# A change to a kernel

A Trainium2 kernel in raw Bass. Each change is traced through the code before it is run; then its result is given, and at the end why.

## The inputs

From the reference program:

~~~python
D_MODEL = 1024
BATCH = 1
SEQ = 256
DEPTH = 2
Q_BLOCK = 128
A_HEADS = 4
A_DH = 64
A_DV = 2 * A_DH
B_HEADS = 8
B_DH = 64
B_PATTERNS = ((128, 1), (512, 4), (2048, 16))
C_HEADS = 8
C_Q_RANK = 384
C_KV_RANK = 256
C_NOPE = 64
C_ROPE = 32
C_DV = 64
ROPE_THETA = 10000.0
N_BRANCHES = 3
BRANCH_WIDTH = A_HEADS * A_DV
MEM_TOKENS = 256
X_HEADS = 4
X_DH = 64
N_GROUPS = 4
EXPERTS_PER_GROUP = 8
N_EXPERTS = N_GROUPS * EXPERTS_PER_GROUP
TOP_K = 2
D_EXPERT = 512
EXPERT_BLOCK = 128
NORM_EPS = 1e-6
COL_SIZES = (A_HEADS * 2 * A_DH, A_HEADS * 2 * A_DH, A_HEADS * A_DV,
             B_HEADS * B_DH, B_HEADS * B_DH, B_HEADS * B_DH,
             C_Q_RANK, C_KV_RANK, C_ROPE, N_BRANCHES * D_MODEL)
IN_COLS = sum(COL_SIZES)
kernel_name = 'hybrid_gated_encoder_block'
_drawn_inputs = setup_inputs
def setup_inputs(seed: int = 0) -> dict:
    key = jax.random.key(seed)
    ks = jax.random.split(key, 32)
    f32 = jnp.float32
    def nrm(k, shape, scale):
        return jax.random.normal(k, shape, f32) * scale
    def gain(k, shape):
        return 1.0 + 0.05 * jax.random.normal(k, shape, f32)
    L, D = DEPTH, D_MODEL
    return {
        'x': nrm(ks[0], (BATCH, SEQ, D), 1.0),
        'mem': nrm(ks[1], (BATCH, MEM_TOKENS, D), 1.0),
        'positions': jnp.broadcast_to(jnp.arange(SEQ, dtype=jnp.int32), (BATCH, SEQ)),
        'mix_norm_g': gain(ks[2], (L, D)),
        'w_in': nrm(ks[3], (L, D, IN_COLS), D ** -0.5),
        'diff_lambda': nrm(ks[4], (L, 4, A_DH), 0.1),
        'diff_subln_g': gain(ks[5], (L, A_DV)),
        'mla_q_norm_g': gain(ks[6], (L, C_Q_RANK)),
        'w_uq': nrm(ks[7], (L, C_Q_RANK, C_HEADS * (C_NOPE + C_ROPE)), C_Q_RANK ** -0.5),
        'mla_kv_norm_g': gain(ks[8], (L, C_KV_RANK)),
        'w_ukv': nrm(ks[9], (L, C_KV_RANK, C_HEADS * (C_NOPE + C_DV)), C_KV_RANK ** -0.5),
        'w_branch': nrm(ks[10], (L, N_BRANCHES, BRANCH_WIDTH, D), BRANCH_WIDTH ** -0.5),
        'w_out': nrm(ks[11], (L, D, D), D ** -0.5),
        'cross_norm_g': gain(ks[12], (L, D)),
        'mem_norm_g': gain(ks[13], (L, D)),
        'w_xq': nrm(ks[14], (L, D, X_HEADS * X_DH), D ** -0.5),
        'w_xkv': nrm(ks[15], (L, D, 2 * X_HEADS * X_DH), D ** -0.5),
        'w_xo': nrm(ks[16], (L, X_HEADS * X_DH, D), (X_HEADS * X_DH) ** -0.5),
        'ffn_norm_g': gain(ks[17], (L, D)),
        'w_group': nrm(ks[18], (L, D, N_GROUPS), D ** -0.5),
        'b_group': nrm(ks[19], (L, N_GROUPS), 0.01),
        'w_router': nrm(ks[20], (L, D, N_EXPERTS), D ** -0.5),
        'b_router': nrm(ks[21], (L, N_EXPERTS), 0.01),
        'w1': nrm(ks[22], (L, N_EXPERTS, D, D_EXPERT), D ** -0.5),
        'w3': nrm(ks[23], (L, N_EXPERTS, D, D_EXPERT), D ** -0.5),
        'w2': nrm(ks[24], (L, N_EXPERTS, D_EXPERT, D), D_EXPERT ** -0.5),
        'final_norm_g': gain(ks[25], (D,)),
    }
def setup_inputs(seed=0):
    import zlib
    import numpy as np
    out = dict(_drawn_inputs(seed))
    spreads = {}
    factors = {'mla_q_norm_g': 3.007, 'mla_kv_norm_g': 2.775, 'cross_norm_g': 3.116, 'b_router': 2.749}
    for name, (base, spread) in spreads.items():
        noise = np.random.default_rng([zlib.crc32(name.encode()), seed]).standard_normal(out[name].shape)
        drawn = base * np.exp(spread * noise) if base else spread * noise
        out[name] = __import__('jax').numpy.asarray(drawn.astype(out[name].dtype))
    for name, factor in factors.items():
        out[name] = (out[name] * factor).astype(out[name].dtype)
    return out
~~~

## The kernel

This version passes the check below. Parts that the changes do not touch are left out, as marked.

~~~python
import math
from contextlib import ExitStack
import concourse.bass as bass
from concourse import mybir
F32 = mybir.dt.float32
I32 = mybir.dt.int32
U32 = mybir.dt.uint32
ALU = mybir.AluOpType
ACT = mybir.ActivationFunctionType
AX_X = mybir.AxisListType.X
P = 128
DEPTH, D, SEQ = 2, 1024, 256
KD = D // P
TT = SEQ // P
A_HEADS, A_DH, A_DV = 4, 64, 128
B_HEADS, B_DH = 8, 64
B_PATTERNS = ((128, 1), (512, 4), (2048, 16))
C_HEADS, C_NOPE, C_ROPE, C_DV = 8, 64, 32, 64
C_Q_RANK, C_KV_RANK = 384, 256
C_DH = C_NOPE + C_ROPE
ROPE_THETA = 10000.0
X_HEADS, X_DH = 4, 64
N_BRANCHES, WIDTH = 3, 512
N_GROUPS, PER_GROUP, N_EXPERTS, D_EXPERT = 4, 8, 32, 512
EPS = 1e-6
TWO_PI = (6.28125, 0.0019350051879882812, 3.0199159795e-07)
NORM_BANKS = (3, 4, 6, 7)
SUM_BANKS = (0, 1, 2, 5)
CROSS_BANKS = (0, 1, 3, 4)
END_BANKS = (5, 2, 0, 1)
ROW_BANKS = (5, 1)
TURN_BANKS = {(1, 0): ((3, 0), (4, 0), (6, 0), (7, 0)), (1, 1): ((0, 0), (2, 0), (0, 2), (2, 2)),
              (2, 0): ((6, 0), (7, 0), (0, 0), (5, 0)), (2, 1): ((1, 0), (7, 2), (0, 2), (5, 2))}
SETUP_ANGLES = 24
ROUTE_STEPS = 24
GROUP_COLS = 8
ROOT_STEPS, HALF_ROOT_STEPS = 10, 12
ROOT_START = 0x5F3759DF
FAR = -1e30
RING = 12
SLOT = 2048
CAP = 32
QUAD = 4
QUADS = N_EXPERTS // QUAD
PASSES = SEQ // CAP
NPB = 3
ROWS_IN, ROWS_OUT = SLOT // D_EXPERT, SLOT // D
CHECK = 4
MEM_SQUARES, MEM_ROOT, MEM_TURN, MEM_KEYS, MEM_VALUES = 2, 3, 5, 6, 7
OFF_AQ, OFF_AK, OFF_AV = 0, 512, 1024
OFF_BQ, OFF_BK, OFF_BV = 1536, 2048, 2560
OFF_CQ, OFF_CKR, OFF_GATE = 3072, 3712, 3744
C_ID, C_BEFORE, C_ONES, C_IOTA, C_GID, C_INV, C_LAM = 0, 128, 256, 384, 417, 449, 450
C_STRIP = 456
STRIP = SEQ + P
C_TURN = C_STRIP + B_HEADS * STRIP
N_CONST = C_TURN + 3 * P
def slopes(n):
    return [2.0 ** (-8.0 * i / n) for i in range(1, n + 1)]
def lam_init(layer):
    return 0.8 - 0.6 * math.exp(-0.3 * layer)
def shape_constants():
    import numpy as np
    c = np.zeros((P, N_CONST), np.float32)
    r = np.arange(P)
    c[:, C_ID:C_ID + P] = r[:, None] == r[None, :]
    c[:, C_BEFORE:C_BEFORE + P] = r[:, None] < r[None, :]
    c[:, C_ONES:C_ONES + P] = 1.0
    half, e = C_ROPE // 2, r % C_ROPE
    same = e[:, None] == e[None, :]
    swap = 1.0 * (e[:, None] == e[None, :] - half) - 1.0 * (e[:, None] == e[None, :] + half)
    strip = r[:, None] // C_ROPE == r[None, :] // C_ROPE
    c[:, C_TURN:] = np.concatenate([same, swap, swap * strip], axis=1)
    c[:, C_IOTA:C_IOTA + N_EXPERTS + 1] = np.arange(N_EXPERTS + 1)
    c[:, C_GID:C_GID + N_EXPERTS] = np.arange(N_EXPERTS) // PER_GROUP
    inv = np.float32(ROPE_THETA) ** (-np.arange(0, C_ROPE, 2, dtype=np.float32) / np.float32(C_ROPE))
    c[:, C_INV] = np.concatenate([inv, inv])[e]
    for layer in range(DEPTH):
        c[:, C_LAM + layer] = lam_init(layer)
        c[:, C_LAM + DEPTH + layer] = 1.0 - lam_init(layer)
    dist = np.abs(np.arange(STRIP)[None, :] - P - r[:, None])
    times = sum((dist % dil == 0) & (dist <= win // (2 * dil) * dil) for win, dil in B_PATTERNS)
    many = np.where(times > 0, np.log(np.maximum(times, 1)), FAR)
    for h, s in enumerate(slopes(B_HEADS)):
        c[:, C_STRIP + h * STRIP:C_STRIP + (h + 1) * STRIP] = many - s * dist
# ... lines 86 to 91 stand in the diff
EARLY_DOUBLES = ("aq", "ak", "av", "bq", "bk", "bv")
AQ, AK, AV, BQ, BK, BV = range(6)
GATES = [(_pair, _n) for _pair in range(4) for _n in range(N_BRANCHES)]
GATE_DOUBLES = [(2 * _i, 2 * _i + 1) for _i in range(6)]
T_BRANCH = {}
def gate_col(g):
    return OFF_GATE + GATES[g][1] * D + GATES[g][0] * 256
def add_double(low, high):
    DOUBLES.append(len(TURNS))
    TURNS.extend([("in", low), ("in", high), ("sums", 0), ("sums", 1)])
def add_gates(n):
    add_double(*[gate_col(g) for g in GATE_DOUBLES[n]])
def add_branches(pair):
    for n in range(N_BRANCHES):
        T_BRANCH[pair, n] = len(TURNS) + n // 2
    TURNS.extend([("branch01", pair), ("branch2", pair)])
for _at in (OFF_AQ, OFF_AK, OFF_AV, OFF_BQ, OFF_BK):
    add_double(_at, _at + 256)
T_C = len(TURNS)
TURNS += [("in", OFF_CQ), ("in", OFF_CQ + 256), ("in_last", 3584)]
add_double(OFF_BV, OFF_BV + 256)
T_UQ = len(TURNS)
TURNS += [("uq", 0), ("uq", 384), ("ukv", 0)]
add_gates(0)
add_gates(1)
add_branches(0)
add_gates(2)
add_branches(1)
add_gates(3)
add_gates(4)
add_branches(2)
add_gates(5)
add_branches(3)
ND = len(DOUBLES)
NE = len(EARLY_DOUBLES)
DOUBLE_BANKS = [(0, 2, 1), (5, 3, 5), (2, 4, 2), (6, 7, 6), (0, 1, 0), (1, 0, 1),
                (0, 1, 0), (1, 0, 1), (5, 6, 5), (2, 3, 2), (4, 5, 4), (7, 2, 7)]
# ... lines 129 to 139 stand in the diff
TURNS += [("out", (_half, _kg)) for _half in range(2) for _kg in range(2)]
EXTRA = 10
AHEAD = [KD + i for i in range(7)] + [2 * KD, 2 * KD + 1, KD - 1]
AGAIN, AGAIN_AT = [KD - 2, KD - 1], [4, 5]
EMPTY = -(len(TURNS) - EXTRA - len(AGAIN)) % RING
Q_BASE = len(TURNS) - EXTRA - len(AGAIN)
PER_QUAD = 2 * KD + 2 * (D_EXPERT // P)
PER_LAYER = Q_BASE + QUADS * PER_QUAD + EMPTY
assert PER_QUAD % RING == 0 and PER_LAYER % RING == 0
CUT = len(TURNS) + RING
CUT_COLS = ((0, 512, 1), (512, 1024, 2), (1024, 2048, QUAD))
JOBS = [(n, T_C + i, 1, e) for i, (n, e) in enumerate([("c0", "dve"), ("c1", "dve"), ("c2", "dve")])]
JOBS += [("kr", None, 0, "dve"), ("cs", None, 0, "act"),
         ("cq0", T_UQ, 0, "act"), ("cqr", T_UQ, 1, "act"), ("cq1", T_UQ + 1, 1, "act"),
         ("ck0", T_UQ + 2, 0, "act"), ("cr", None, 0, "dve"), ("ck1", T_UQ + 2, 0, "dve"),
         ("as0", None, 0, "act"), ("as1", None, 0, "act"),
         ("cv0", T_UQ + 2, 0, "dve"), ("cv1", T_UQ + 2, 1, "dve")]
JOB_NAMES = [j[0] for j in JOBS]
FILL = {4: ["c0"], 6: ["c1"], 7: ["c2"], 8: ["kr", "cs"], 12: ["cq0"], 13: ["cqr", "cq1"], 14: ["ck0", "cr"],
        15: ["ck1", "as0", "as1"], 16: ["cv0"], 17: ["cv1"]}
HALF_FILL = {3: "c0", 5: "c1"}
assert JOB_NAMES == [n for i in sorted(FILL) for n in FILL[i]]
A0, B0, C0, X0, NI = 0, 8, 16, 24, 28
PRODUCED = X0 // 2 + NI - X0
OUTS = 14
SQUARES, SQUARES_AT = 12, {1: 0, 2: 4, 3: 8}
TURNED, TURNED_AT = 12, (0, 4, 8)
COPIES, COPIES_AT, COPIES_DVE = 10, (0, 2, 6), 8
END_ROOT_STEPS = 6
ROOTS = 4 * HALF_ROOT_STEPS + 2 * END_ROOT_STEPS
ROOTS_AT = {n: 2 * (n - 1) * HALF_ROOT_STEPS for n in (1, 2, 3)}
def unit(i):
    return divmod(i, 2) if i < X0 else (X0 // 2 + (i - X0) % 2, (i - X0) // 2)
LAG_T, LAG_PV, LAG_OUT = 2, 3, 4
def count_before(kind, n):
    return sum(kind(j) for j in JOBS[:n + 1])
def bass_hybrid_encoder(nc, x_in, mem_in, pos_in, mix_norm_g, w_in, diff_lambda, diff_subln_g, mla_q_norm_g,
                        w_uq, mla_kv_norm_g, w_ukv, w_branch, w_out, cross_norm_g, mem_norm_g, w_xq, w_xkv,
                        w_xo, ffn_norm_g, w_group, b_group, w_router, b_router, w1, w3, w2, final_norm_g,
                        consts, out):
    ctx = ExitStack()
    with ctx:
        def sb(name, shape, dt=F32):
            return ctx.enter_context(nc.sbuf_tensor(name, shape, dt))
        def sem(name):
            return ctx.enter_context(nc.semaphore(name))
        ring = sb("ring", [P, RING, SLOT])
        con = sb("con", [P, C_STRIP])
        shared = sb("shared", [P, B_HEADS * STRIP + 5 * SEQ])
        strips = shared[:, 0:B_HEADS * STRIP]
        cT = shared[:, B_HEADS * STRIP:].rearrange("p (c n) -> p c n", n=SEQ)
        x = sb("x", [P, TT, D])
        h = sb("h", [P, TT, D])
        hT = sb("hT", [P, KD, SEQ])
        gain = sb("gain", [P, D])
        q0 = sb("q0", [P, KD, SEQ])
        k0 = sb("k0", [P, 4, 2 * SEQ])
        v0 = sb("v0", [P, TT, 512])
        q1 = sb("q1", [P, 4, SEQ])
        k1 = sb("k1", [P, 4, 2 * SEQ])
        v1 = sb("v1", [P, TT, 512])
        kx_wide = sb("kx_wide", [P, 2, 4 * SEQ])
        kx = kx_wide[:, 0, 0:2 * SEQ].rearrange("p (a n) -> p a n", a=2)
        ka, kb = (k[:, 0:2, :].rearrange("p a (b n) -> p (a b) n", n=SEQ) for k in (k0, k1))
        vx = sb("vx", [P, TT, 256])
        prob = sb("prob", [P, NPB, 2, SEQ])
        probT = sb("probT", [P, 2, 2, TT, P])
        oa = sb("oa", [P, 4, SEQ])
        wide = kx_wide[:, 1, :].rearrange("p (a n) -> p a n", a=4)
        dist = sb("dist", [P, TT, SEQ])
        ropes = sb("ropes", [P, 2, SEQ])
        small = sb("small", [P, 64])
        flag = sb("flag", [P, 1], I32)
        gcol = sb("gcol", [P, DEPTH, 6])
        xcol = sb("xcol", [P, 2, KD])
        mcol = sb("mcol", [P, KD])
        mixcol = small[:, 28:28 + KD]
        lamt = sb("lamt", [P, DEPTH])
        stat = sb("stat", [P, 16])
        root = sb("root", [P, 2 * TT, 5])
# ... lines 220 to 226 left out
        before = con[:, C_BEFORE:C_BEFORE + P]
# ... lines 228 to 368 left out
        def double_out(n):
            if n in (AV, BV):
# ... lines 371 to 380 left out
        def double_bank(n, part):
            b = DOUBLE_BANKS[n][{"p1": 0, "p2": 0, "p6": 1, "p7": 1, "p4": 1, "q5": 2, "q3": 2}[part]]
            return bank[b][:, 0:SEQ].rearrange("p (c n) -> p c n", n=P)
        def double_spare(n):
            a = cT[:, 4, :] if n == NE else k1[:, 3, 0:SEQ] if n == BV else wide[:, 2 + n % 2, :]
# ... lines 386 to 674 left out
        def _(act):
# ... lines 676 to 749 left out
            def copy_double(l, n, parts=PARTS):
                c11, c21, c12, c22 = double_out(n)
                s = double_scale(n)
                for part in parts_of(n):
                    if part not in parts or part not in copies_of(n):
                        continue
                    wait_double_made(act, l, n, part)
                    b = double_bank(n, part)
                    if part == "p1":
                        last = nc.scalar.activation(c21, b, ACT.Copy, scale=s)
                    elif part == "p6":
                        last = nc.scalar.activation(c12, b, ACT.Copy, scale=-s)
                    elif part == "p2":
                        last = nc.scalar.activation(c11, b, ACT.Tanh if n >= NE else ACT.Copy, scale=s)
                    elif part == "p7":
                        last = nc.scalar.activation(c22, b, ACT.Copy, scale=-s)
                    else:
                        if l * ND + n >= 2:
                            act.wait_ge(double_joined, (l * ND + n - 2) * DOUBLE_JOINED + 3)
                        if n == NE + 1:
                            act.wait_ge(ca_normed, l * 6 + 6)
                        last = nc.scalar.activation(double_spare(n), b, ACT.Copy, scale=s)
                    last.then_inc(double_copied, 1)
# ... lines 773 to 800 left out
                nc.scalar.activation(yexp[:, 0:512], bank[6][:, :], ACT.Copy).then_inc(S["y_act"], 1)
            def load_mem():
                for t in range(TT):
                    act.dma_start(memx[:, t, :], mem_in[0, t * P:(t + 1) * P, :]).then_inc(mem_tile_in[t], 16)
            load_mem()
            act.dma_start(wxk, w_xkv[0, :, 0:256].rearrange("(k p) n -> p k n", p=P)).then_inc(first_wxk_in, 16)
            act.dma_start(x[:, :, :], x_in[0].rearrange("(t p) n -> p t n", p=P)).then_inc(x_in_s, 16)
            act.wait_ge(setup_pool, 1)
            nc.scalar.activation(small[:, 63:64], stat[:, 8:9], ACT.Square)
            mem_squares(0)
            mem_copies(0)
            first_squares()
            mem_row(0)
            for l in range(DEPTH):
                copy_hT(l)
                copy_double(l, 0)
                copy_double(l, 1)
                if l == 0:
                    act.wait_ge(setup_dve, SETUP_ANGLES)
                    nc.scalar.activation(ropes[:, 0, :], angles[:, 0, :], ACT.Sin)
                    nc.scalar.activation(ropes[:, 1, :], angles[:, 1, :], ACT.Sin)
                    nc.scalar.activation(small[:, 4:8], small[:, 0:4], ACT.Exp).then_inc(setup_act, 1)
                copy_double(l, 2)
                copy_double(l, 3)
                def exps(i):
                    pb, m = i % NPB, mx[:, i % NPB, :]
                    act.wait_ge(maxed, l * NI + (i + 1))
                    plain = i >= C0
                    t = unit(i)[1]
                    if X0 <= i:
                        act.wait_ge(root_step, root_done(l, 1, t))
                    if i >= NPB:
                        act.wait_ge(probs_turned, l * NI + (i - NPB + 1))
                    for j in range(2):
                        src = score_banks(i)[:, j, :] if plain else prob[:, pb, j, :]
                        last = nc.scalar.activation(prob[:, pb, j, :], src, ACT.Exp, bias=m[:, j:j + 1],
                                                    scale=rstd(t) if i >= X0 else 1.0, accum_out=sm[:, pb, j:j + 1])
                    last.then_inc(exped, 1)
                def copy_probsT(i):
                    act.wait_ge(probs_turned, l * NI + (i + 1))
                    u, b = unit(i)
                    n = 1 if i < B0 else 2
                    src = turn_bank(i)[:, 0:n * 256].rearrange("p (j c n) -> p j c n", c=TT, n=P)
                    if i < X0:
                        if i == 2:
                            wait_gain_used(act, l)
                        if u >= 2:
                            act.wait_ge(pv_done, l * PRODUCED + (u - 1))
                        dst = unit_probsT(u)[:, 0:n, :, b * P:(b + 1) * P]
                    else:
                        act.wait_ge(pv_done, l * PRODUCED + (X0 // 2 - 1 if i < X0 + 2 else X0 // 2 + i - X0 - 1))
                        dst = probT[:, i % 2, :, :, :]
                    nc.scalar.activation(dst, src, ACT.Copy).then_inc(probsT_copied, 1)
                for i in range(X0 + LAG_OUT):
                    if LAG_T <= i < X0 + LAG_T:
                        copy_probsT(i - LAG_T)
                    if i == 8:
                        wait_copied(act, l, "c2")
                        nc.scalar.activation(c_squares[2], cT[:, 4, :], ACT.Square).then_inc(ca_squared, 1)
                    if i < X0:
                        exps(i)
                    if i == 5:
                        wait_copied(act, l, "c0")
                        nc.scalar.activation(c_squares[0], cT[:, 0:2, :], ACT.Square).then_inc(ca_squared, 1)
                    if i == 7:
                        wait_copied(act, l, "c1")
                        nc.scalar.activation(c_squares[1], cT[:, 2:4, :], ACT.Square).then_inc(ca_squared, 1)
                    if i == 12:
                        act.wait_ge(out_copied, l * OUTS + 4)
                        act.wait_ge(ca_normed, l * 6 + 5)
                        nc.scalar.activation(wide[:, :, :], oa[:, :, :], ACT.Square).then_inc(ca_squared, 1)
                    for name in FILL.get(i, []):
                        if JOBS[JOB_NAMES.index(name)][3] == "act" and name != "cs":
                            if name == "cq0":
                                wait_copied(act, l, "cs")
                            job(l, name)
                    if i == 15:
                        wait_copied(act, l, "as1")
                        nc.scalar.activation(wide[:, :, :], wide[:, :, :], ACT.Exp, scale=-0.5).then_inc(ca_rstd, 1)
                    if i == 9:
                        copy_double(l, BV, ("p1",))
                        wait_double_joined(act, l, BK)
                        job(l, "cs")
                    elif i in PIECES:
                        copy_double(l, *PIECES[i])
                    if i == 24:
                        tanh_double(l, NE)
                tanh_double(l, NE + 1)
                copy_double(l, NE + 2)
                tanh_double(l, NE + 2)
                copy_double(l, NE + 3)
                copy_double(l, NE + 4, PARTS[:3])
                tanh_double(l, NE + 3)
                copy_double(l, NE + 4, PARTS[3:])
                tanh_double(l, NE + 4)
                copy_double(l, NE + 5)
                tanh_double(l, NE + 5)
                act.wait_ge(xcol_in, 48 + l * 32)
                def cross_queries(t):
                    act.wait_ge(xq_made, l * 2 + (t + 1))
                    nc.scalar.activation(q1[:, 0:2, t * P:(t + 1) * P], banks[:, t:2 * t + 2:t + 1, 0:P],
                                         ACT.Copy, scale=X_DH ** -0.5).then_inc(qx_copied, 1)
                half_squares(l, 1, 0, 0, h[:, 0, 0:512])
                half_squares(l, 1, 0, 1, h[:, 0, 512:1024])
                half_copies(l, 1, 0, 0)
                half_copies(l, 1, 0, 1)
                half_squares(l, 1, 1, 0, h[:, 1, 0:512])
                cross_queries(0)
                exps(X0)
                half_copies(l, 1, 1, 0)
                exps(X0 + 1)
                half_squares(l, 1, 1, 1, h[:, 1, 512:1024])
                half_copies(l, 1, 1, 1)
                copy_probsT(X0)
                cross_queries(1)
                copy_probsT(X0 + 1)
                exps(X0 + 2)
                exps(X0 + 3)
                copy_probsT(X0 + 2)
                copy_probsT(X0 + 3)
                act.wait_ge(hT_dve, l * COPIES_DVE + COPIES_AT[2])
                half_squares(l, 2, 0, 0, v0[:, 0, :])
                half_squares(l, 2, 0, 1, v0[:, 1, :])
                half_copies(l, 2, 0, 0)
                half_copies(l, 2, 0, 1)
                act.wait_ge(squared, l * SQUARES + SQUARES_AT[2] + 2)
                half_squares(l, 2, 1, 0, v0[:, 0, :])
                half_copies(l, 2, 1, 0)
                half_squares(l, 2, 1, 1, v0[:, 1, :])
                half_copies(l, 2, 1, 1)
                for t in range(TT):
                    act.wait_ge(gained, l * 4 + (2 * t + 2))
                    act.wait_ge(root_step, root_done(l, 2, t))
                    nc.scalar.activation(h[:, t, :], h[:, t, :], ACT.Copy, scale=rstd(t)).then_inc(h_made, 1)
                act.wait_ge(route_ask, l + 1)
                for t in range(TT):
                    nc.scalar.activation(small[:, 16 + 4 * t:20 + 4 * t], logit[:, t, 0:N_GROUPS], ACT.Exp,
                                         bias=small[:, 10 + t:11 + t], accum_out=small[:, 24 + 2 * t:25 + 2 * t])
                    nc.scalar.activation(small[:, 25 + 2 * t:26 + 2 * t], top[:, t, 2, 1:2], ACT.Exp,
                                         bias=small[:, 12 + t:13 + t]).then_inc(route_exp, 1)
                S = main_r
                first = bank[0][:, :].rearrange("p (c n) -> p c n", c=4)
                act.wait_ge(first_gathered, l + 1)
                nc.scalar.activation(xt[:, 0:2, :], bank[5][:, 0:2 * P].rearrange("p (c n) -> p c n", c=2), ACT.Copy).then_inc(first_xt, 1)
                act.wait_ge(S["gathered"], l * (2 * QUADS) + 1)
                nc.scalar.activation(xt[:, 2:4, :], first[:, 2:4, :], ACT.Copy).then_inc(S["xt_act"], 1)
                for q in range(QUADS):
                    if q == 1 and l < DEPTH - 1:
                        act.wait_ge(slot_free, done_at(l, 0, 2 * KD - 1))
                        load_mem()
                    if q == MEM_SQUARES and l < DEPTH - 1:
                        mem_squares(l + 1)
                    if q == MEM_TURN and l < DEPTH - 1:
                        mem_copies(l + 1)
                    if q == MEM_KEYS and l < DEPTH - 1:
                        mem_row(l + 1)
                    if q == CHECK:
                        act.wait_ge(placed, l + 1)
                        plain(act)
                        over = act.value_load(flag[0:1, 0:1], min_val=0, max_val=1)
                        with act.If(over > 0):
                            with act.Fori(0, PASSES - 1) as p:
                                with act.Fori(0, QUADS) as mq:
                                    rd = act.snap(more) + p * QUADS + mq
                                    experts_round(more_r, lambda e: e.wait_ge(more_free, rd * PER_QUAD + (RING + KD)),
                                                  rd, False, True)
# ... lines 967 to 992 left out
        def _(dve):
# ... lines 994 to 1210 left out
            def join_double(l, n):
# ... lines 1212 to 1214 left out
                wait_double_copied(dve, l, n, "p6")
                nc.vector.tensor_tensor(c12, c12, c21, ALU.subtract).then_inc(double_joined, 1)
                wait_double_copied(dve, l, n, "p7")
                nc.vector.tensor_tensor(c22, c22, c21, ALU.subtract).then_inc(double_joined, 1)
                wait_double_copied(dve, l, n, "q5")
                dve.wait_ge(double_joined, done + 2)
                nc.vector.tensor_tensor(c22, c22, double_spare(n), ALU.add).then_inc(double_joined, 1)
                wait_double_made(dve, l, n, "p4")
                nc.vector.scalar_tensor_tensor(c21, double_bank(n, "p4"), s, c21, ALU.mult, ALU.add).then_inc(double_joined, 1)
                wait_double_made(dve, l, n, "q3")
                nc.vector.scalar_tensor_tensor(c12, double_bank(n, "q3"), s, c12, ALU.mult, ALU.add).then_inc(double_joined, 1)
# ... lines 1226 to 1350 left out
            for l in range(DEPTH):
# ... lines 1352 to 1370 left out
                for i in range(X0 + LAG_OUT + 1):
                    if i == 3:
                        join_double(l, BK)
                    if i == 12:
                        join_double(l, BV)
# ... lines 1376 to 1395 left out
                    if i in (1, 4, 5, 6):
                        sum_double(l, BV, (max(i - 3, 0),))
# ... lines 1398 to 1618 left out
        def _(pe):
# ... lines 1620 to 1661 left out
            def job(l, name, first=True, rest=True):
                n = JOB_NAMES.index(name)
                turn, frees = JOBS[n][1:3]
                if first:
                    if n < 2:
                        wait_double_joined(pe, l, BK)
                    elif name in ("cq0", "cqr"):
                        wait_double_joined(pe, l, BV)
# ... lines 1670 to 1735 left out
            def double(l, n, parts=PARTS):
# ... lines 1737 to 1740 left out
                by_token = n in (AV, BV)
# ... lines 1742 to 1761 left out
                for part in parts_of(n):
                    if part not in parts:
                        continue
                    if part == "p1":
# ... lines 1766 to 1769 left out
                    elif part == "p6":
# ... lines 1771 to 1774 left out
                    elif part == "p2":
                        wait_double_copied(pe, l, n, "p1")
                        last = product(bank[a], low[:, 4:8, :], a12, False)
                    elif part == "p7":
                        wait_double_copied(pe, l, n, "p6")
# ... lines 1780 to 1782 left out
                    elif part == "q5":
                        if c == a:
                            wait_double_copied(pe, l, n, "p2")
# ... lines 1786 to 1790 left out
                    elif part == "p4":
                        wait_double_copied(pe, l, n, "p7")
                        wait_sum(4)
                        last = product(bank[b], sums2[:, 4:8, :], a22, False)
                    else:
                        wait_double_copied(pe, l, n, "q5")
# ... lines 1797 to 1803 left out
            def wait_bank_free(l, n, b):
# ... lines 1805 to 1808 left out
                elif n == BV:
# ... lines 1810 to 1914 left out
            def products(l, u):
                pe.wait_ge(probsT_copied, l * NI + (2 * u + 2))
                if 2 * u == B0:
                    wait_double_joined(pe, l, BV)
# ... lines 1919 to 2300 left out
~~~

## The check

Each version is built for the chip and then run in the instruction-level simulator with its race detector on. The run must end, and the outputs must be finite and agree with the reference within bounds. A version can fail by a data race, a semaphore race, a deadlock, NaN or inf, wrong values, a read of memory that it has not written, or a refusal by the build. The simulator fills memory that was never written with NaN and refuses most reads of bytes that still belong to an earlier tile.

## Change 1, to the kernel above

~~~diff
--- before.py
+++ after.py
@@ -86,6 +86,7 @@
     return c
 SIDE_A, SIDE_B, SUM_LOW, SUM_HIGH = range(4)
 PARTS = ("p1", "p6", "p2", "p7", "q5", "p4", "q3")
+PARTS_BV = ("p1", "p2", "p6", "q5", "p7", "p4", "q3")
 FIRST_PARTS = ("p1", "q5", "p6", "p2", "p7", "q3", "p4")
 DOUBLE_MADE, DOUBLE_COPIED, DOUBLE_JOINED = 6, 5, 5
 TURNS, DOUBLES = [], []
@@ -129,11 +130,11 @@
 BRANCH_BANK = {(0, 0): 2, (0, 1): 3, (0, 2): 4, (1, 0): 7, (1, 1): 0, (1, 2): 1,
                (2, 0): 6, (2, 1): 0, (2, 2): 1, (3, 0): 3, (3, 1): 4, (3, 2): 5}
 PIECES = {0: (BK, ("p1", "p6", "p2")), 1: (BK, ("p7", "q5")), 2: (BK, ("p4", "q3")),
-          9: (BV, ("p1",)), 10: (BV, ("p6", "p2", "p7")), 11: (BV, ("q5", "p4", "q3")),
+          9: (BV, ("p1", "p2")), 10: (BV, ("p6", "q5", "p7")), 11: (BV, ("p4", "q3")),
           18: (NE, ("p1",)), 19: (NE, ("p6", "p2")), 20: (NE, ("p7", "q5")), 21: (NE, ("p4", "q3")),
           22: (NE + 1, ("p1", "p6")), 23: (NE + 1, ("p2", "p7")), 24: (NE + 1, ("q5", "p4")), 25: (NE + 1, ("q3",))}
 def parts_of(n):
-    return PARTS if n else FIRST_PARTS
+    return PARTS_BV if n == BV else PARTS if n else FIRST_PARTS
 def copies_of(n):
     return [part for part in parts_of(n) if part not in ("q3", "p4")]
 T_OUT = len(TURNS)
~~~

### Trace

1. The hunks in order.
 - A new tuple `PARTS_BV = ("p1", "p2", "p6", "q5", "p7", "p4", "q3")`.
 - `PIECES`: entry 9 becomes `(BV, ("p1", "p2"))`, entry 10 `("p6", "q5", "p7")`, entry 11 `("p4", "q3")`.
 - `parts_of(BV)` returns `PARTS_BV`, so `copies_of(BV)` becomes p1, p2, p6, q5, p7. Touched: PSUM banks of double 5 and the semaphores `double_copied`, `double_joined` and the one behind `wait_double_made`.

2. Banks. `BV` is 5, and `DOUBLE_BANKS[5]` is `(1, 0, 1)`: p1 and p2 use bank 1, p6, p7 and p4 bank 0, q5 and q3 bank 1. Is each bank's order in the new sequence still sound? Bank 1 sees p1, p2, q5, q3; bank 0 sees p6, p7, p4. Within each bank the relative order is the old one. Each later product waits for its predecessor's copy: p2 for p1, q5 for p2 (since `c == a`), p7 for p6, p4 for p7, q3 for q5. The order as designed is consistent.

3. Counts expected. `DOUBLE_COPIED` is 5 and `copies_of(BV)` still has five members, each copy doing `last.then_inc(double_copied, 1)`. The body of `wait_double_copied` is left out; in the sequence of `copies_of`, the thresholds above the double's base would be p1=1, p2=2, p6=3, q5=4, p7=5.

4. Which copies does the Scalar engine really issue? Its unit loop reads: `if i == 9:` `copy_double(l, BV, ("p1",))`, then the BK wait and `job(l, "cs")`, and only `elif i in PIECES:` `copy_double(l, *PIECES[i])`. Trip 9 thus takes the literal tuple and never consults `PIECES[9]`. In `copy_double` the test `part not in parts` drops p2. Trip 10 takes `("p6", "q5", "p7")`; trip 11 takes `("p4", "q3")`, neither of which is in `copies_of`. Other printed `copy_double` calls in the layer body name other doubles. So p2 of BV is copied nowhere: four increments arrive instead of five.

5. Before the change, trip 9 literal p1 and trip 10 `("p6", "p2", "p7")` plus trip 11 q5 gave five. The literal agreed with the old entry 9 and disagrees with the new one.

6. Run layer 0 by hand, from the base of BV. The copy of p1 gives 1. TensorE makes p2 in bank 1 after its wait on p1, and nobody reads it. It makes p6 in bank 0; the copy into `c12` gives 2. TensorE's q5 waits on "p2", threshold 2, which the p6 copy satisfies; q5 overwrites bank 1, same-engine order with p2. The q5 copy goes to `double_spare` and gives 3. The p7 wait on "p6" is 3: met, with p6 truly copied earlier on the same queue. The p7 copy gives 4. Then p4 executes `wait_double_copied(pe, l, n, "p7")`, threshold 5, with the count stopped at 4.

7. Can a later copy supply the fifth increment? The Scalar engine's next one is `18: (NE, ("p1",))`, whose copy begins with `wait_double_made(act, l, n, part)` for NE p1. TensorE would have to make that product after passing p4 of BV on its own in-order queue. It cannot, so the Scalar engine also stops. If the hidden count instead used the old order, the p7 wait would pass but q5's threshold would be 5, and q3's `wait_double_copied(pe, l, n, "q5")` would block equally.

8. The Vector engine. `join_double(l, BV)` at trip 12 needs p7 and q5 copied, then p4 and q3 made; it stops too under either numbering. `products` at `2 * u == B0` needs `wait_double_joined(pe, l, BV)`, which never comes.

9. Could something fail earlier? `c11` of BV is left without its values, but its consumers stand behind the BV join. The weakened q5 wait permits an overwrite of bank 1, yet the missing copy means no reader of p2 exists there to collide with. All `double_copied` increments come from one engine in queue order, so no rival increments meet a wait. The early p2 uses `low[:, 4:8, :]` and `a12`; the left-out lines do not show their arrival waits.

10. Weighing: the missing p2 copy is certain on every schedule and in layer 0. Its increment is absent, TensorE waits inside BV, and the Scalar and Vector engines then wait on TensorE. The forecast is a deadlock before any wrong value reaches an output.

Verdict before the run: it deadlocks (chance of passing: 2 in 100).

### Result

The version deadlocked.

~~~text
DeadlockException: Deadlock detected!
simulate(): machine quiescent with 6 timeline(s) still parked — deadlock:
  Core 0: ACT waits for PE, PE waits for ACT.
  The program has branches, so an instruction said to be still to come may never run.
  Core 0: ACT is stuck at I-1840 (EventSemaphore, just before kernel.py:854): probs_turned (Sem181) is 10 and must be >= 11. PE I-6238 (Matmult, kernel.py:1914) would add 1, but comes 16 instructions after I-6218, where PE is stuck; 45 more instructions would add to it.
  Core 0: PE is stuck at I-6218 (EventSemaphore, just before kernel.py:1747): double_copied (Sem166) is 29 and must be >= 30. ACT I-1907 (Activation, kernel.py:760) would add 1, but comes 47 instructions after I-1840, where ACT is stuck; 88 more instructions would add to it.
  Core 0: DVE is stuck at I-3369 (TensorTensor, kernel.py:1219): double_copied (Sem166) is 29 and must be >= 30. ACT I-1907 (Activation, kernel.py:760) would add 1, but comes 47 instructions after I-1840, where ACT is stuck; 88 more instructions would add to it.
  Core 0: PL is stuck at I-1589 (EventSemaphore, just before kernel.py:633): ca_normed (Sem171) is 5 and must be >= 6. DVE I-3478 (TensorScalarPtr, kernel.py:1431) would add 1, but comes 65 instructions after I-3369, where DVE is stuck; 6 more instructions would add to it.
  Core 0: SP is stuck at I-107 (DMACopy, kernel.py:505): slot_free (Sem112) is 35 and must be >= 36. PE I-6229 (Matmult, kernel.py:1747) would add 4, but comes 9 instructions after I-6218, where PE is stuck; 151 more instructions would add to it.
~~~

## Trying a fix

Steps 4 to 6 hold this fault. `double_copied` of 29 is five doubles times five plus BV's four copies; PE and DVE need 30. ACT's literal `("p1",)` bypasses the new entry 9. Reading `PIECES[9]` there supplies p2's copy and keeps the reordering.

~~~diff
--- before.py
+++ after.py
@@ -880,5 +880,5 @@
                         nc.scalar.activation(wide[:, :, :], wide[:, :, :], ACT.Exp, scale=-0.5).then_inc(ca_rstd, 1)
                     if i == 9:
-                        copy_double(l, BV, ("p1",))
+                        copy_double(l, *PIECES[9])
                         wait_double_joined(act, l, BK)
                         job(l, "cs")
~~~

ACT now copies p1 and p2 at trip 9, so BV reaches 30 and `c11` gets its values. DVE still waits for p7, now the fifth copy, before joining. The new risk is that ACT waits for p2 before `job(l, "cs")`; a left-out TensorE dependence on that job could close a cycle. Bank order and the copy waits look sound, so a pass is likely. Chance of passing: 88 in 100.

The patched version passed the check.

The pass confirms that reading `PIECES[9]` cures the deadlock, with the reordering kept; the patched version was not run on a chip. It gives up one freedom: ACT's `job(l, "cs")` now follows p2's copy, and the cycle feared in the forecast, a guess at left-out lines, did not arise. "before joining" is false: `join_double` subtracts into `c12` after p6, ahead of its p7 wait.

## Why change 1 failed

The rule comes from the code: every member of `copies_of(n)` must be issued once, or the count falls short. The trip-9 literal was sound in the passing kernel because entry 10 held p2.

A chip would hang too: the Trainium skill's "Debugging Trainium Hangs" names unsatisfiable semaphore waits as a cause.

The trace in hindsight. The forecast before the first run was right. Step 4 decided it by comparing the literal at trip 9 with the table; step 6 found the shortfall.

Step 7 is imprecise in one place and false in another. Its argument shows that ACT cannot pass the copy of NE's p1, but ACT stops earlier, in trip 12's `copy_probsT(10)`, at `probs_turned` 10 of 11. The false part is "the p7 wait would pass but q5's threshold would be 5", which skips the first block: in the old numbering p2 is third, and q5's wait on p2 would meet a count of 2.

Step 3's thresholds rested on a left-out body. The Vector engine's stop at the p7 subtraction, waiting for 30, settles p7 as the fifth. Step 10 is loose in having the Vector engine wait on TensorE: it waits directly on `double_copied`, which ACT increments, and reaches TensorE only through ACT.

To carry over. When a schedule table such as `PIECES` is reordered, check each index for a branch that bypasses the table with a literal, and count that every part in `copies_of` is still issued exactly once.
